# A change to a kernel

A Trainium2 kernel in Tile. Each change is traced through the code before it is run; then its result is given, and at the end why.

## The inputs

From the reference program:

~~~python
D_MODEL = 1024
BATCH = 1
SEQ = 256
DEPTH = 1
D_MIX = D_MODEL
MLSTM_HEADS = 4
MLSTM_DQK = D_MODEL // 16
MLSTM_DV = D_MODEL // 8
GDN_HEADS = 4
GDN_DK = D_MODEL // 8
GDN_DV = D_MODEL // 8
CONV_K = 4
CHUNK = 64
GATE_SOFTCAP = 15.0
ML_QK = MLSTM_HEADS * MLSTM_DQK
ML_V = MLSTM_HEADS * MLSTM_DV
GD_QK = GDN_HEADS * GDN_DK
GD_V = GDN_HEADS * GDN_DV
SPLIT_SIZES = (ML_QK, ML_QK, ML_V, ML_V, MLSTM_HEADS, MLSTM_HEADS,
               GD_QK, GD_QK, GD_V, GD_V, GDN_HEADS, GDN_HEADS)
SPLIT_OFFSETS = tuple(int(o) for o in np.cumsum(SPLIT_SIZES)[:-1])
D_IN_PROJ = int(sum(SPLIT_SIZES))
N_MEM = 256
XA_HEADS = 4
XA_DH = D_MODEL // XA_HEADS
N_EXPERTS = 32
TOP_K = 4
D_EXPERT = D_MODEL
SWIGLU_LIMIT = 7.0
SWIGLU_ALPHA = 1.702
MOE_BLOCK = 256
DEEPNORM_ALPHA = (2.0 * DEPTH) ** 0.25
DEEPNORM_BETA = (8.0 * DEPTH) ** -0.25
LN_EPS = 1e-5
NORM_EPS = 1e-6
kernel_name = 'hybrid_mlstm_gdn_memxattn_moe_deepnorm'
~~~

The reference program's inputs, by name, type and shape:

~~~text
x: float32 [1, 256, 1024]
mem: float32 [1, 256, 1024]
w_in: float32 [1, 1024, 3600]
mlstm_b_i: float32 [1, 4]
mlstm_b_f: float32 [1, 4]
mlstm_norm_w: float32 [1, 512]
gdn_conv_w: float32 [1, 4, 1536]
gdn_a_log: float32 [1, 4]
gdn_dt_bias: float32 [1, 4]
gdn_norm_w: float32 [1, 128]
w_out: float32 [1, 1024, 1024]
ln1_g: float32 [1, 1024]
ln1_b: float32 [1, 1024]
xa_wq: float32 [1, 1024, 1024]
xa_wk: float32 [1, 1024, 1024]
xa_wv: float32 [1, 1024, 1024]
xa_wo: float32 [1, 1024, 1024]
ln2_g: float32 [1, 1024]
ln2_b: float32 [1, 1024]
router_w: float32 [1, 1024, 32]
router_b: float32 [1, 32]
exp_w_gu: float32 [1, 32, 1024, 2048]
exp_b_gu: float32 [1, 32, 2048]
exp_w_down: float32 [1, 32, 1024, 1024]
exp_b_down: float32 [1, 32, 1024]
ln3_g: float32 [1, 1024]
ln3_b: float32 [1, 1024]
~~~

## The kernel

This version passes the check below. Parts that the changes do not touch are left out, as marked.

~~~python
import math
from contextlib import ExitStack
import concourse.bass as bass
import concourse.tile as tile
from concourse import mybir
from concourse.masks import make_identity
from concourse._compat import with_exitstack
F32 = mybir.dt.float32
F32R = mybir.dt.float32r
BF16 = mybir.dt.bfloat16
I32 = mybir.dt.int32
U32 = mybir.dt.uint32
AF = mybir.ActivationFunctionType
ALU = mybir.AluOpType
AX = mybir.AxisListType
P = 128
D = 1024
KT = 8
T = 256
NH = 4
NE = 32
SLOTS = 64
ALPHA = 2.0 ** 0.25
LN_EPS = 1e-5
NORM_EPS = 1e-6
BIG = 1.0e30
OFF = 10000.0
RSQRT_MAGIC = 1597463007.0
C_MLQ, C_MLK, C_MLV, C_MLO = 0, 256, 512, 1024
C_IF, C_GQ, C_GK, C_GV, C_GZ, C_BA = 1536, 1544, 2056, 2568, 3080, 3592
RINGS = (6, 5, 6)
@with_exitstack
def kernel_body(
# ... lines 34 to 36 left out
    gdn_norm_w, w_out, ln1_g, ln1_b, xa_wq, xa_wk, xa_wv, xa_wo, ln2_g, ln2_b,
    router_w, router_b, exp_w_gu, exp_b_gu, exp_w_down, exp_b_down, ln3_g, ln3_b,
    out,
    dbg=None,
    n_experts=NE,
    slots=SLOTS,
):
    nc = tc.nc
    dbg = dbg or {}
    cst = ctx.enter_context(tc.tile_pool(name="cst", bufs=1, side="left"))
    psp = ctx.enter_context(tc.tile_pool(name="psp", bufs=8, space=bass.MemoryType.PSUM))
    def psum(name):
        return psp.tile([P, 512], F32, tag="ps", name=name)
    def tap(name, ap, sl):
        if name in dbg:
            nc.sync.dma_start(dbg[name][sl], ap)
    ident = cst.tile([P, P], F32, tag="ident", name="ident")
    make_identity(nc, ident)
    rings = [ctx.enter_context(tc.tile_pool(name="ring0", bufs=RINGS[0], side="left"))]
    def chunk(name, r=0):
        return rings[r].tile([P, 2048], F32, tag=f"w{r}", name=name)
    com = ctx.enter_context(tc.tile_pool(name="com", bufs=1, side="left"))
    cw_s = ExitStack()
    cw = cw_s.enter_context(tc.tile_pool(name="cw", bufs=1, side="left"))
    mix_s = ExitStack()
    mix = mix_s.enter_context(tc.tile_pool(name="mix", bufs=1, side="right"))
    def ct(shape, tag, dtype=F32, name=None, bufs=None):
        return com.tile(shape, dtype, tag=tag, name=name or tag, bufs=bufs)
    def wt(shape, tag, dtype=F32, name=None, bufs=None):
        return cw.tile(shape, dtype, tag=tag, name=name or tag, bufs=bufs)
    def ft(shape, tag, dtype=F32, name=None, bufs=None):
        return mix.tile(shape, dtype, tag=tag, name=name or tag, bufs=bufs)
    x_sb = [ct([P, D], f"x{c}") for c in range(2)]
    for c in range(2):
        nc.sync.dma_start(x_sb[c], x[0, c * P:(c + 1) * P, :])
    gst = ft([P, KT, 16], "gst")
    nc.scalar.dma_start(gst[:, :, 0:8], w_in[0, :, C_IF:C_IF + 8].rearrange("(k p) c -> p k c", p=P))
    nc.scalar.dma_start(gst[:, :, 8:16], w_in[0, :, C_BA:C_BA + 8].rearrange("(k p) c -> p k c", p=P))
# ... lines 75 to 84 left out
    gnw = ft([P, P], "gnw")
    nc.scalar.dma_start(gnw, gdn_norm_w.to_broadcast([P, P]))
    mnw = ft([P, 512], "mnw")
    nc.scalar.dma_start(mnw, mlstm_norm_w.to_broadcast([P, 512]))
    def w_block(src, c0, name):
        tv = chunk(name).rearrange("p (k c) -> p k c", k=KT)
        nc.sync.dma_start(tv, src[0, :, c0:c0 + 256].rearrange("(k p) c -> p k c", p=P))
        return tv
    def split_block(tv):
        his, los = [], []
        for hf in range(2):
            hi = wt([P, 4, 256], "whi", F32R, bufs=3)
            lo = wt([P, 4, 256], "wlo", F32R, bufs=3)
            nc.scalar.activation(hi, tv[:, hf * 4:hf * 4 + 4, :], AF.Copy)
            nc.vector.tensor_sub(lo, tv[:, hf * 4:hf * 4 + 4, :], hi)
            his.append(hi)
            los.append(lo)
        return (lambda k, a, b: his[k // 4][:, k % 4, a:b]), (lambda k, a, b: los[k // 4][:, k % 4, a:b])
    def mm3(o, lh, ll, rh, rl, first, last):
        nc.tensor.matmul(o, lh, rh, start=first, stop=False)
        nc.tensor.matmul(o, lh, rl, start=False, stop=False)
        nc.tensor.matmul(o, ll, rh, start=False, stop=last)
    def proj_feat(o, wsp, j, xs):
        wh, wl = wsp
        for k in range(KT):
            mm3(o, wh(k, j * P, j * P + P), wl(k, j * P, j * P + P),
                xs[0][:, k, :], xs[1][:, k, :], k == 0, k == KT - 1)
    def proj_tok(o, wsp, c, xs):
        wh, wl = wsp
        for k in range(KT):
            mm3(o, xs[0][:, k, c * P:c * P + P], xs[1][:, k, c * P:c * P + P],
                wh(k, 0, 256), wl(k, 0, 256), k == 0, k == KT - 1)
    def transpose_split(src, c, xs):
        for q in range(2):
            ps = psum("ps_tr")
            pv = ps.rearrange("p (k t) -> p k t", k=4)
            for i in range(4):
                k = q * 4 + i
                nc.tensor.transpose(pv[:, i, :], src[:, k * P:k * P + P], ident)
            nc.scalar.activation(xs[0][:, q * 4:q * 4 + 4, c * P:c * P + P], pv, AF.Copy)
            nc.vector.tensor_sub(xs[1][:, q * 4:q * 4 + 4, c * P:c * P + P], pv,
                                 xs[0][:, q * 4:q * 4 + 4, c * P:c * P + P])
    def xs_pair(tag="xt"):
        return (ct([P, KT, T], tag + "h", F32R), ct([P, KT, T], tag + "l", F32R))
    def rsqrt(o, a, t):
        nc.vector.tensor_scalar(t.bitcast(I32), a.bitcast(I32), 1, None, ALU.logical_shift_right)
        nc.vector.tensor_scalar(o.bitcast(I32), t.bitcast(I32), -1.0, RSQRT_MAGIC, ALU.mult, ALU.add)
        for _ in range(3):
            nc.vector.tensor_tensor(t, o, o, ALU.mult)
            nc.vector.tensor_tensor(t, t, a, ALU.mult)
            nc.vector.tensor_scalar(t, t, -0.5, 1.5, ALU.mult, ALU.add)
            nc.vector.tensor_tensor(o, o, t, ALU.mult)
    def v4(a):
        return a.rearrange("p (h s) -> p h s", h=NH)
    def bc4(m):
        return m.unsqueeze(1).to_broadcast([P, NH, P])
    xs = xs_pair()
    for c in range(2):
        transpose_split(x_sb[c], c, xs)
    gpad = wt([P, KT, P], "whi", F32, "gpad", bufs=3)
    nc.gpsimd.memset(gpad, 0.0)
    for (dst, s) in ((0, 4), (32, 12), (64, 0), (96, 8)):
        nc.gpsimd.tensor_copy(gpad[:, :, dst:dst + 4], gst[:, :, s:s + 4])
    gph = wt([P, KT, P], "whi", F32R, "gph", bufs=3)
    gpl = wt([P, KT, P], "wlo", F32R, "gpl", bufs=3)
    nc.scalar.activation(gph, gpad, AF.Copy)
    nc.vector.tensor_sub(gpl, gpad, gph)
    ps_cv = psum("ps_cv")
    nc.tensor.transpose(ps_cv[:, 0:48], cvr, ident[0:48, 0:48])
    convw = ft([P, 4, 12], "convw")
    nc.vector.tensor_scalar(convw.rearrange("p j b -> p (j b)"), ps_cv[:, 0:48], 0.5, None, ALU.mult)
    ps_g = psum("ps_g")
    for k in range(KT):
        mm3(ps_g[:, 0:T], gph[:, k, :], gpl[:, k, :], xs[0][:, k, :], xs[1][:, k, :], k == 0, k == KT - 1)
    b15 = ft([P, 1], "b15")
    nc.vector.tensor_scalar(b15, bcol, 1.0 / 15.0, None, ALU.mult)
# ... lines 161 to 169 left out
    RA = ft([64, T], "RA")
    RD = ft([64, T], "RD")
    RB = ft([32, T], "RB")
    RC = ft([64, P], "RC")
# ... lines 174 to 187 left out
    nc.vector.tensor_tensor(r_t, r_t, r_e, ALU.subtract)
    nc.vector.scalar_tensor_tensor(r_t, r_f, 0.0, r_t, ALU.max, ALU.add)
    nc.vector.tensor_scalar(r_t, r_t, sgn, None, ALU.mult)
    cum = ft([64, T], "cum")
# ... lines 192 to 196 left out
    nc.vector.scalar_tensor_tensor(RA[0:32], r_i, 15.0, cum[0:32], ALU.mult, ALU.subtract)
    nc.vector.tensor_tensor_scan(RD[0:32, 0:P], ones_r[0:32], RA[0:32, 0:P], 0.0, ALU.mult, ALU.max)
    cmi = ft([32, 1], "cmi")
    nc.vector.tensor_tensor(cmi, RD[0:32, P - 1:P], cum[0:32, P - 1:P], ALU.add)
    nc.vector.tensor_tensor_scan(RD[0:32, P:T], ones_r[0:32], RA[0:32, P:T], cmi, ALU.mult, ALU.max)
    nc.vector.tensor_tensor(RB, RD[0:32], cum[0:32], ALU.add)
    nc.vector.tensor_scalar(RC[0:32], RA[0:32, 0:P], cum[0:32, P - 1:P], None, ALU.add)
    ps_c = psum("ps_c")
    for c in range(2):
        cs = slice(c * P, c * P + P)
        nc.tensor.transpose(ps_c[:, c * 160:c * 160 + 64], RA[:, cs], ident[0:64, 0:64])
        nc.tensor.transpose(ps_c[:, c * 160 + 64:c * 160 + 128], RD[:, cs], ident[0:64, 0:64])
        nc.tensor.transpose(ps_c[:, c * 160 + 128:c * 160 + 160], RB[:, cs], ident[0:32, 0:32])
    nc.tensor.transpose(ps_c[:, 320:384], RC, ident[0:64, 0:64])
    gc = ft([P, 384], "gcols")
    nc.vector.tensor_copy(gc, ps_c[:, 0:384])
# ... lines 213 to 223 left out
    nc.scalar.activation(eg1, gcum_c[1], AF.Exp)
    ti = ft([P, P], "r_f", I32, "ti")
    si = ft([P, P], "r_w", I32, "si")
    nc.gpsimd.iota(ti, pattern=[[0, P]], base=0, channel_multiplier=1)
    nc.gpsimd.iota(si, pattern=[[1, P]], base=0, channel_multiplier=0)
# ... lines 229 to 233 left out
    for lv in range(7):
        b = float(2 ** lv)
        m = ft([P, P], f"mask{lv}")
        nc.vector.tensor_scalar(m, xf, b, None, ALU.is_ge)
# ... lines 238 to 252 left out
    def conv_silu(ps, blk, o):
        y = ft([P, T], "cv_y", bufs=2)
        s = ft([P, T], "cv_s", bufs=2)
        nc.vector.tensor_scalar(y, ps, convw[:, 3, blk:blk + 1], None, ALU.mult)
        for sh in range(1, 4):
            nc.vector.scalar_tensor_tensor(y[:, sh:T], ps[:, 0:T - sh], convw[:, 3 - sh, blk:blk + 1], y[:, sh:T],
                                           ALU.mult, ALU.add)
        nc.scalar.activation(s, y, AF.Tanh)
        nc.vector.scalar_tensor_tensor(o, s, 1.0, y, ALU.add, ALU.mult)
    ps_q2 = None
    for (c0, blk0, kind) in ((C_GK, 4, "k"), (C_GV, 8, "v"), (C_GQ, 0, "q")):
        for hp in range(2):
            wsp = split_block(w_block(w_in, c0 + hp * 256, f"wg{kind}{hp}"))
            for j in range(2):
                h = hp * 2 + j
                ps = psum("ps_p")
                proj_feat(ps[:, 0:T], wsp, j, xs)
                if kind == "k":
                    conv_silu(ps[:, 0:T], blk0 + h, kT[h])
                    pt = psum("ps_t")
                    nc.tensor.transpose(pt[:, 0:P], kT[h][:, 0:P], ident)
                    nc.vector.tensor_scalar(k0[:, h, :], pt[:, 0:P], kend[:, h:h + 1], None, ALU.mult)
                elif kind == "q":
                    conv_silu(ps[:, 0:T], blk0 + h, qT[h])
                    sq = ft([P, T], "cv_s", name="sq", bufs=2)
                    nc.gpsimd.tensor_tensor(sq, qT[h], qT[h], ALU.mult)
                    if ps_q2 is None:
                        ps_q2 = psum("ps_q2")
                    nc.tensor.matmul(ps_q2[h * 32:h * 32 + 32, 0:T], ones_c, sq, start=True, stop=True)
                else:
# ... lines 283 to 285 left out
                    for c in range(2):
                        nc.tensor.transpose(pt[:, c * P:c * P + P], y[:, c * P:c * P + P], ident)
                    for c in range(2):
                        nc.scalar.activation(bv[c][:, h, :], pt[:, c * P:c * P + P], AF.Copy)
# ... lines 290 to 292 left out
    for c in range(2):
        nc.tensor.transpose(pt[:, c * P:c * P + P], q2[:, c * P:c * P + P], ident)
    rq = ft([P, 2, NH], "rq")
    rqa = ft([P, 2, NH], "rqa")
    rqt = ft([P, 2, NH], "rqt")
    nc.vector.tensor_scalar(rqa, pt[:, 0:T].rearrange("p (c h r) -> p c h r", c=2, h=NH)[:, :, :, 0],
                            NORM_EPS, float(P), ALU.add, ALU.mult)
    rsqrt(rq, rqa, rqt)
    rk = ft([P, 2, NH], "rk")
    rkt = ft([P, 2, NH], "rkt")
    QD, Nm = [], []
    qe = ft([P, NH, P], "qe")
    du_l, dl_l, pk_l = [], [], []
    for c in range(2):
        cs = slice(c * P, c * P + P)
        pg = psum("ps_gb")
        for h in range(NH):
            nc.tensor.matmul(pg[:, h * P:h * P + P], ident[0:64, 32 + h:33 + h].to_broadcast([64, P]), RD[:, cs],
                             start=True, stop=True)
        dl = ft([P, NH, P], f"n{c}", name="dl")
        du = ft([P, NH, P], f"qd{c}", name="du")
        for h in range(NH):
            gh = gcum_c[c][:, h:h + 1]
            nc.vector.scalar_tensor_tensor(du[:, h, :], pg[:, h * P:h * P + P], gh, up_neg, ALU.subtract, ALU.add)
            nc.vector.scalar_tensor_tensor(dl[:, h, :], pg[:, h * P:h * P + P], gh, low_neg, ALU.subtract, ALU.subtract)
        nc.scalar.activation(du, du, AF.Exp)
        nc.scalar.activation(dl, dl, AF.Exp, scale=-1.0)
# ... lines 320 to 323 left out
    for c in range(2):
# ... lines 325 to 330 left out
        for h in range(NH):
            nc.vector.scalar_tensor_tensor(jk, pk[:, h * P:h * P + P], 1.0, ident, ALU.mult, ALU.mult,
                                           accum_out=ssq[:, c, h:h + 1])
    nc.vector.tensor_scalar(ssq, ssq, NORM_EPS, None, ALU.add)
# ... lines 335 to 339 left out
    for c in range(2):
# ... lines 341 to 344 left out
        Nm.append(n)
    rsqrt(rk, ssq, rkt)
    for c in range(2):
        nc.vector.tensor_tensor(rk[:, c, :], rk[:, c, :], beta_c[c], ALU.mult)
    nbeg = ft([P, NH], "nbeg")
    nc.vector.scalar_tensor_tensor(nbeg, br2[:, 1, :], -1.0, eg1, ALU.mult, ALU.mult)
    for c in range(2):
        for h in range(NH):
            nc.gpsimd.tensor_scalar(bv[c][:, h, :], bv[c][:, h, :], rk[:, c, h:h + 1], None, ALU.mult)
    tms, ums = [], []
    for c in range(2):
# ... lines 356 to 359 left out
        nc.gpsimd.tensor_tensor(no, n, bc4(masks[0]), ALU.mult)
        nc.vector.tensor_tensor(tm, bc4(ident), no, ALU.subtract)
        pw = psum("ps_w")
        for h in range(NH):
            nc.tensor.transpose(pw[:, h * P:h * P + P], no[:, h, :], ident)
        nc.vector.tensor_tensor(um, bc4(ident), v4(pw), ALU.subtract)
        tms.append(tm)
        ums.append(um)
# ... lines 368 to 425 left out
    for h in range(NH):
        nc.tensor.matmul(po[:, h * P:h * P + P], qe[:, h, :], s1[:, h, :], start=True, stop=False)
        nc.tensor.matmul(po[:, h * P:h * P + P], QD[1][:, h, :], vn1[:, h, :], start=False, stop=True)
    o_ps.append(po)
    def head_out(c, po_h, dn, gate, col0, hs):
        k = len(hs)
        ss = ft([P, 4], "ho_s", bufs=2)
        f2 = ft([P, 4], "ho_f", bufs=2)
# ... lines 434 to 483 left out
    for hp in range(2):
# ... lines 485 to 487 left out
        for j in range(2):
            h = hp * 2 + j
            rows = slice(j * 64, j * 64 + 64)
            cm = pcm[:, j * T:j * T + T]
            nc.tensor.matmul(cm, ident[0:64, h:h + 1].to_broadcast([64, P]), RD, start=True, stop=True)
            pst = psum("ps_st")
            nc.tensor.matmul(pst[:, 0:T], mkT[rows, hp, 0:P], mqT[rows, hp, :], start=True, stop=True)
# ... lines 495 to 501 left out
            nc.tensor.matmul(pov[0][:, j, :], sd[:, 0, :], mv[0][:, h, :], start=True, stop=True)
            nc.tensor.matmul(pov[1][:, j, :], sd[:, 1, :], mv[0][:, h, :], start=True, stop=False)
            nc.tensor.matmul(pov[1][:, j, :], sd[:, 2, :], mv[1][:, h, :], start=False, stop=True)
        for c in range(2):
            dn = ft([P, 2], "dn", bufs=2)
            d1 = pov[c][:, :, P:P + 1].rearrange("p h o -> p (h o)")
            nc.vector.tensor_scalar(dn, d1, -1.0, None, ALU.mult)
            nc.vector.tensor_tensor(dn, dn, d1, ALU.max)
            nc.vector.tensor_tensor(dn, dn, em[c][:, hp * 2:hp * 2 + 2], ALU.max)
            nc.vector.reciprocal(dn, dn)
            head_out(c, lambda i: pov[c][:, i, 0:P], dn, og[c], 0, (hp * 2, hp * 2 + 1))
    for c in range(2):
        tap("mixed", mixed[c], slice(c * P, c * P + P))
    ms = xs_pair()
    for c in range(2):
        transpose_split(mixed[c], c, ms)
    mix_s.close()
    def bcast(src, tag):
        t = ct([P, D], tag)
        nc.scalar.dma_start(t, src.to_broadcast([P, D]))
        return t
    def layer_norm(pre, g, b, o, add_eng=None):
        st = ct([P, 2, 6], "ln_st", bufs=2)
        mv_ = ct([P, 2], "ln_mv", bufs=2)
        va = ct([P, 1], "ln_va", bufs=2)
        rs = ct([P, 1], "ln_rs", bufs=2)
        rt = ct([P, 1], "ln_rt", bufs=2)
        for q in range(2):
            nc.vector.bn_stats(st[:, q, :], pre[:, q * 512:q * 512 + 512])
        nc.vector.bn_aggr(mv_, st.rearrange("p a b -> p (a b)"))
        nc.vector.tensor_scalar(va, mv_[:, 1:2], LN_EPS, None, ALU.add)
        rsqrt(rs, va, rt)
        nc.vector.tensor_scalar(o, pre, mv_[:, 0:1], rs, ALU.subtract, ALU.mult)
        nc.vector.tensor_tensor(o, o, g, ALU.mult)
        (add_eng or nc.gpsimd).tensor_tensor(o, o, b, ALU.add)
    g_b = bcast(ln1_g, "lng")
    b_b = bcast(ln1_b, "lnb")
    for j in range(4):
        wsp = split_block(w_block(w_out, j * 256, f"wout{j}"))
        for c in range(2):
            ps = psum("ps_p")
            proj_tok(ps[:, 0:T], wsp, c, ms)
            js = slice(j * 256, j * 256 + 256)
            nc.vector.scalar_tensor_tensor(x_sb[c][:, js], x_sb[c][:, js], ALPHA, ps[:, 0:T], ALU.mult, ALU.add)
    for c in range(2):
        layer_norm(x_sb[c], g_b, b_b, x_sb[c], nc.vector)
        tap("x1", x_sb[c], slice(c * P, c * P + P))
    rings.append(ctx.enter_context(tc.tile_pool(name="ring1", bufs=RINGS[1], side="right", reuse_waits="tile")))
    att_s = ExitStack()
    att = att_s.enter_context(tc.tile_pool(name="att", bufs=1, side="right"))
    def at(shape, tag, dtype=F32, name=None, bufs=None):
        return att.tile(shape, dtype, tag=tag, name=name or tag, bufs=bufs)
    kTm = at([P, KT, T], "kTm")
    vm = [at([P, D], f"vm{c}") for c in range(2)]
    mem_sb = chunk("mem").rearrange("p (c f) -> p c f", c=2)
    nc.sync.dma_start(mem_sb, mem[0].rearrange("(c p) f -> p c f", p=P))
    mts = (at([P, KT, T], "mth", F32R), at([P, KT, T], "mtl", F32R))
    for c in range(2):
        transpose_split(mem_sb[:, c, :], c, mts)
    for j in range(4):
        wsp = split_block(w_block(xa_wk, j * 256, f"wk{j}"))
        for i in range(2):
            ps = psum("ps_p")
            proj_feat(ps[:, 0:T], wsp, i, mts)
            nc.scalar.activation(kTm[:, j * 2 + i, :], ps[:, 0:T], AF.Copy)
    for j in range(4):
        wsp = split_block(w_block(xa_wv, j * 256, f"wvm{j}"))
        for c in range(2):
            ps = psum("ps_p")
            proj_tok(ps[:, 0:T], wsp, c, mts)
            nc.scalar.activation(vm[c][:, j * 256:j * 256 + 256], ps[:, 0:T], AF.Copy)
    xs1 = xs_pair()
    for c in range(2):
        transpose_split(x_sb[c], c, xs1)
    qTm = at([P, KT, T], "mth", name="qTm")
    oth = (wt([P, KT, T], "mixed", F32R, "oth"), wt([P, KT, T], "otl", F32R))
    for h in range(NH):
        wsp = split_block(w_block(xa_wq, h * 256, f"wq{h}"))
        for i in range(2):
            ps = psum("ps_p")
            proj_feat(ps[:, 0:T], wsp, i, xs1)
            nc.scalar.activation(qTm[:, h * 2 + i, :], ps[:, 0:T], AF.Copy)
        ps_s = psum("ps_s")
        pr = at([P, 2, T], "pr", bufs=2)
        mx = at([P, 2], "sm_m", bufs=2)
        sm = at([P, 2], "sm_s", bufs=2)
        for c in range(2):
            for i in range(2):
                nc.tensor.matmul(ps_s[:, c * T:c * T + T], qTm[:, h * 2 + i, c * P:c * P + P], kTm[:, h * 2 + i, :],
                                 start=(i == 0), stop=(i == 1))
        nc.vector.tensor_reduce(mx, ps_s.rearrange("p (c m) -> p c m", c=2), AX.X, ALU.max)
        nc.vector.tensor_scalar(mx, mx, -1.0 / 16.0, None, ALU.mult)
        for c in range(2):
            nc.scalar.activation(pr[:, c, :], ps_s[:, c * T:c * T + T], AF.Exp, bias=mx[:, c:c + 1], scale=1.0 / 16.0,
                                 accum_out=sm[:, c:c + 1])
        nc.vector.reciprocal(sm, sm)
        for c in range(2):
            nc.vector.tensor_scalar(pr[:, c, :], pr[:, c, :], sm[:, c:c + 1], None, ALU.mult)
        pt = psum("ps_t")
        ptv = pt.rearrange("p (m t) -> p m t", m=2)
        for c in range(2):
            for m in range(2):
                nc.tensor.transpose(ptv[:, m, c * P:c * P + P], pr[:, c, m * P:m * P + P], ident)
        pT = at([P, 2, T], "pT", bufs=2)
        nc.scalar.activation(pT, ptv, AF.Copy)
        po = psum("ps_o")
        pov = po.rearrange("p (i t) -> p i t", i=2)
        for i in range(2):
            f = h * 2 + i
            for m in range(2):
                nc.tensor.matmul(pov[:, i, :], vm[m][:, f * P:f * P + P], pT[:, m, :], start=(m == 0), stop=(m == 1))
        nc.scalar.activation(oth[0][:, h * 2:h * 2 + 2, :], pov, AF.Copy)
        nc.vector.tensor_sub(oth[1][:, h * 2:h * 2 + 2, :], pov, oth[0][:, h * 2:h * 2 + 2, :])
    att_s.close()
    g_b = bcast(ln2_g, "lng")
    b_b = bcast(ln2_b, "lnb")
    for j in range(4):
        wsp = split_block(w_block(xa_wo, j * 256, f"wxo{j}"))
        for c in range(2):
            ps = psum("ps_p")
            proj_tok(ps[:, 0:T], wsp, c, oth)
            js = slice(j * 256, j * 256 + 256)
            nc.vector.scalar_tensor_tensor(x_sb[c][:, js], x_sb[c][:, js], ALPHA, ps[:, 0:T], ALU.mult, ALU.add)
    for c in range(2):
        layer_norm(x_sb[c], g_b, b_b, x_sb[c], nc.vector)
        tap("x2", x_sb[c], slice(c * P, c * P + P))
    cw_s.close()
    moe = ctx.enter_context(tc.tile_pool(name="moe", bufs=1, side="left"))
    rings.append(ctx.enter_context(tc.tile_pool(name="ring2", bufs=RINGS[2], side="right", reuse_waits="tile")))
    def mt(shape, tag, dtype=F32, name=None, bufs=None):
        return moe.tile(shape, dtype, tag=tag, name=name or tag, bufs=bufs)
    rw = mt([P, KT, NE], "rw")
    nc.scalar.dma_start(rw, router_w[0].rearrange("(k p) e -> p k e", p=P))
    rb = mt([P, NE], "rb")
    nc.scalar.dma_start(rb, router_b.to_broadcast([P, NE]))
    bgu = mt([P, 512], "bgu")
    nc.scalar.dma_start(bgu, exp_b_gu[0].rearrange("e (q f) -> (e q) f", f=512))
    bdn = mt([64, 512], "bdn")
    for h in range(2):
        nc.scalar.dma_start(bdn[h * 32:h * 32 + 32, :], exp_b_down[0, :, h * 512:h * 512 + 512])
    iom = mt([P, P], "iom")
    nc.gpsimd.iota(iom, pattern=[[0, 2], [1, SLOTS]], base=int(-OFF), channel_multiplier=0,
                   allow_small_or_imprecise_dtypes=True)
    ioe = mt([P, NE], "ioe")
    nc.gpsimd.iota(ioe, pattern=[[1, NE]], base=0, channel_multiplier=0, allow_small_or_imprecise_dtypes=True)
    before = mt([P, P], "before", BF16)
    ones_b = mt([P, P], "ones_b", BF16)
    nc.gpsimd.memset(before, 1.0)
    nc.gpsimd.memset(ones_b, 1.0)
    nc.gpsimd.affine_select(before, before, pattern=[[1, P]], compare_op=ALU.is_gt, fill=0.0, base=0, channel_multiplier=-1)
    idal = mt([P, P], "idal")
    nc.gpsimd.tensor_scalar(idal, ident, ALPHA, None, ALU.mult)
    xb = [[mt([P, D], f"xb{i}_{c}", BF16) for c in range(2)] for i in range(3)]
    G = mt([P, 2, 2, NE], "G")
    Gh = mt([P, 2, NE], "Gh")
    sel = mt([P, 2, NE], "sel", BF16)
    rank = mt([P, 2, NE], "rank")
    x2Tt = ct([P, 2, KT, P], "xth", name="x2Tt")
    x2T = [x2Tt[:, c] for c in range(2)]
    for c in range(2):
        for q in range(2):
            ps = psum("ps_tr")
            pv = ps.rearrange("p (k t) -> p k t", k=4)
            for i in range(4):
                k = q * 4 + i
                nc.tensor.transpose(pv[:, i, :], x_sb[c][:, k * P:k * P + P], ident)
            nc.scalar.activation(x2T[c][:, q * 4:q * 4 + 4, :], pv, AF.Copy)
        pl = psum("ps_l")
        for k in range(KT):
            nc.tensor.matmul(pl[:, 0:NE], x2T[c][:, k, :], rw[:, k, :], start=(k == 0), stop=(k == KT - 1))
        lg = mt([P, NE], "lg", bufs=2)
        nc.vector.tensor_tensor(lg, pl[:, 0:NE], rb, ALU.add)
        tap("lg", lg, slice(c * P, c * P + P))
        v8 = mt([P, 8], "v8", bufs=2)
        i8 = mt([P, 8], "i8", U32, bufs=2)
        f8 = mt([P, 8], "f8", bufs=2)
        nc.vector.max(v8, lg)
        nc.vector.max_index(i8, v8, lg)
        nc.vector.tensor_copy(f8, i8)
        eq = mt([P, NE, 4], "eq", bufs=2)
        nc.vector.tensor_tensor(eq, ioe.unsqueeze(2).to_broadcast([P, NE, 4]),
                                f8[:, 0:4].unsqueeze(1).to_broadcast([P, NE, 4]), ALU.is_equal)
        sf = mt([P, NE], "sf", bufs=2)
        nc.vector.tensor_reduce(sf, eq, AX.X, ALU.add)
        nc.vector.tensor_copy(sel[:, c, :], sf)
        pr_ = psum("ps_r")
        nc.tensor.matmul(pr_[:, 0:NE], before, sel[:, c, :], start=True, stop=(c == 0))
        if c == 1:
            nc.tensor.matmul(pr_[:, 0:NE], ones_b, sel[:, 0, :], start=False, stop=True)
        nc.vector.scalar_tensor_tensor(rank[:, c, :], sf, -OFF, pr_[:, 0:NE], ALU.mult, ALU.add)
        nm = mt([P, 1], "nm", bufs=2)
        g4 = mt([P, 4], "g4", bufs=2)
        gs = mt([P, 1], "gs", bufs=2)
        nc.vector.tensor_scalar(nm, v8[:, 0:1], -1.0, None, ALU.mult)
        nc.scalar.activation(g4, v8[:, 0:4], AF.Exp, bias=nm, accum_out=gs)
        nc.vector.reciprocal(gs, gs)
        nc.vector.tensor_scalar(g4, g4, gs, None, ALU.mult)
        nc.vector.tensor_tensor(eq, eq, g4.unsqueeze(1).to_broadcast([P, NE, 4]), ALU.mult)
        nc.vector.tensor_reduce(G[:, c, 0, :], eq, AX.X, ALU.add)
        nc.vector.tensor_copy(G[:, c, 1, :], G[:, c, 0, :])
        nc.vector.tensor_scalar(Gh[:, c, :], G[:, c, 0, :], 0.5, None, ALU.mult)
    r1t = ct([P, 2, D], "xtl", name="r1t")
    for c in range(2):
        r1 = r1t[:, c, :]
        nc.scalar.activation(xb[0][c], x_sb[c], AF.Copy)
        nc.vector.tensor_sub(r1, x_sb[c], xb[0][c])
        nc.scalar.activation(xb[1][c], r1, AF.Copy)
        nc.vector.tensor_sub(xb[2][c], r1, xb[1][c])
    acc = [[psum(f"acc{c}{h}") for h in range(2)] for c in range(2)]
    pgt = psum("ps_gt")
    for c in range(2):
        nc.tensor.transpose(pgt[0:64, c * P:c * P + P], G[:, c].rearrange("p a e -> p (a e)"), ident)
    GT = mt([64, T], "GT")
    nc.vector.tensor_copy(GT, pgt[0:64, 0:T])
    for c in range(2):
        for h in range(2):
            nc.tensor.matmul(acc[c][h], idal, x_sb[c][:, h * 512:h * 512 + 512], start=True, stop=False,
                             skip_group_check=True)
            nc.tensor.matmul(acc[c][h], GT[h * 32:h * 32 + 32, c * P:c * P + P], bdn[h * 32:h * 32 + 32, :],
                             start=False, stop=False, skip_group_check=True)
    xe_t = ct([P, 2, KT, SLOTS], "lng", name="xe_t")
    aT_t = ct([P, 2, 4, P], "lnb", name="aT_t")
    glu_t = ct([P, 4, 512], "xth", name="glu_t")
    lin_t = ct([P, 4, 512], "xtl", name="lin_t")
    slot_of = [r for r in range(3) for _ in range(RINGS[r])]
    n_chunk = [0]
    def w_chunk(src, name):
        t = chunk(name, slot_of[n_chunk[0] % len(slot_of)])
        n_chunk[0] += 1
        nc.sync.dma_start(t if len(src.shape) == 2 else t.rearrange("p (k f) -> p k f", k=2), src)
        return t
    def load_gu(e):
        return [w_chunk(exp_w_gu[0, e, k * P:k * P + P, :], f"gu{e}_{k}") for k in range(KT)]
    def load_dn(e):
        return [w_chunk(exp_w_down[0, e, i * 256:i * 256 + 256, :].rearrange("(k p) f -> p k f", p=P), f"dn{e}_{i}")
                for i in range(4)]
    def gather(e):
        oh = mt([P, 2, SLOTS], "oh", BF16, bufs=2)
        for c in range(2):
            nc.vector.tensor_scalar(oh[:, c, :], iom[:, 0:SLOTS], rank[:, c, e:e + 1], None, ALU.is_equal)
        ps = psum("ps_x")
        pv = ps.rearrange("p (k s) -> p k s", k=KT)
        for k in range(KT):
            for i in range(3):
                for c in range(2):
                    nc.tensor.matmul(pv[:, k, :], xb[i][c][:, k * P:k * P + P], oh[:, c, :],
                                     start=(i == 0 and c == 0), stop=(i == 2 and c == 1))
        xe = xe_t[:, e % 2]
        nc.scalar.activation(xe, pv, AF.Copy)
        return xe
    def scatter_weights(e):
        og_ = mt([P, 2, P], "ohg", bufs=2)
        for c in range(2):
            nc.vector.tensor_scalar(og_[:, c, :], iom, rank[:, c, e:e + 1], Gh[:, c, e:e + 1], ALU.is_equal, ALU.mult)
        ps = psum("ps_gp")
        for c in range(2):
            nc.tensor.transpose(ps[:, c * P:c * P + P], og_[:, c, :], ident)
        gp = mt([P, T], "gp", bufs=3)
        nc.vector.tensor_copy(gp, ps[:, 0:T])
        return gp
    def gate_up(e, xe, w):
        pgu = [psum("ps_glu"), psum("ps_lin")]
        for i in range(2):
            for h in range(2):
                q = i * 2 + h
                nc.tensor.matmul(pgu[i][h * 64:h * 64 + 64, :], ident[:, 4 * e + q:4 * e + q + 1].to_broadcast([P, 64]), bgu,
                                 start=True, stop=False, skip_group_check=True)
        for k in range(KT):
            for i in range(2):
                for h in range(2):
                    c0 = i * 1024 + h * 512
                    nc.tensor.matmul(pgu[i][h * 64:h * 64 + 64, :], xe[:, k, :], w[k][:, c0:c0 + 512],
                                     start=False, stop=(k == KT - 1), skip_group_check=True)
        gl = glu_t[:, e % 2, :]
        th = glu_t[:, 2 + e % 2, :]
        li = lin_t[:, e % 2, :]
        nc.vector.tensor_scalar(gl, pgu[0], 7.0, None, ALU.min)
        nc.scalar.activation(th, gl, AF.Tanh, scale=0.851)
        nc.vector.tensor_scalar(li, pgu[1], 7.0, -7.0, ALU.min, ALU.max)
        nc.vector.scalar_tensor_tensor(li, li, 1.0, gl, ALU.add, ALU.mult)
        nc.vector.scalar_tensor_tensor(li, th, 1.0, li, ALU.add, ALU.mult)
        ps = psum("ps_at")
        pv = ps.rearrange("p (c s) -> p c s", c=4)
        for c in range(4):
            nc.tensor.transpose(pv[:, c, :], li[:, c * P:c * P + P], ident)
        aT = aT_t[:, e % 2]
        nc.scalar.activation(aT, pv, AF.Copy)
        return aT
    def down(e, aT, w, gp, last):
        py = psum("ps_y")
        for kt in range(KT):
            h, c = kt // 4, kt % 4
            for o in range(2):
                nc.tensor.matmul(py[o * 64:o * 64 + 64, :], aT[:, c, h * 64:h * 64 + 64],
                                 w[kt // 2][:, (kt % 2) * 1024 + o * 512:(kt % 2) * 1024 + o * 512 + 512],
                                 start=(kt == 0), stop=(kt == KT - 1), skip_group_check=True)
        y = lin_t[:, 2 + e % 2, :]
        nc.vector.tensor_copy(y, py)
        for c in range(2):
            for h in range(2):
                nc.tensor.matmul(acc[c][h], gp[h * 64:h * 64 + 64, c * P:c * P + P], y[h * 64:h * 64 + 64, :],
                                 start=False, stop=last, skip_group_check=True)
    xe = gather(0)
    prev = None
    for e in range(n_experts):
        wg = load_gu(e)
        if prev is not None:
            wd = load_dn(e - 1)
        gp = scatter_weights(e)
        aT = gate_up(e, xe, wg)
        if e + 1 < n_experts:
            xe = gather(e + 1)
        if prev is not None:
            down(e - 1, prev[0], wd, prev[1], False)
        prev = (aT, gp)
    wd = load_dn(n_experts - 1)
    gb3 = rings[0].tile([P, 2, D], F32, tag="w0", name="gb3")
    nc.scalar.dma_start(gb3[:, 0, :], ln3_g.to_broadcast([P, D]))
    nc.scalar.dma_start(gb3[:, 1, :], ln3_b.to_broadcast([P, D]))
    down(n_experts - 1, prev[0], wd, prev[1], True)
    for c in range(2):
        st = mt([P, 2, 6], "l3s", bufs=2)
        mv_ = mt([P, 2], "l3m", bufs=2)
        va = mt([P, 1], "l3v", bufs=2)
        rs = mt([P, 1], "l3r", bufs=2)
        rt = mt([P, 1], "l3t", bufs=2)
        o = mt([P, D], "l3o", bufs=2)
        for h in range(2):
            nc.vector.bn_stats(st[:, h, :], acc[c][h])
        nc.vector.bn_aggr(mv_, st.rearrange("p a b -> p (a b)"))
        nc.vector.tensor_scalar(va, mv_[:, 1:2], LN_EPS, None, ALU.add)
        rsqrt(rs, va, rt)
        for h in range(2):
            hs = slice(h * 512, h * 512 + 512)
            nc.vector.tensor_scalar(o[:, hs], acc[c][h], mv_[:, 0:1], rs, ALU.subtract, ALU.mult)
            nc.vector.tensor_tensor(o[:, hs], o[:, hs], gb3[:, 0, hs], ALU.mult)
            nc.vector.tensor_tensor(o[:, hs], o[:, hs], gb3[:, 1, hs], ALU.add)
            nc.sync.dma_start(out[0, c * P:c * P + P, hs], o[:, hs])
_INS = ['x', 'mem', 'w_in', 'mlstm_b_i', 'mlstm_b_f', 'mlstm_norm_w', 'gdn_conv_w', 'gdn_a_log', 'gdn_dt_bias',
        'gdn_norm_w', 'w_out', 'ln1_g', 'ln1_b', 'xa_wq', 'xa_wk', 'xa_wv', 'xa_wo', 'ln2_g', 'ln2_b',
        'router_w', 'router_b', 'exp_w_gu', 'exp_b_gu', 'exp_w_down', 'exp_b_down', 'ln3_g', 'ln3_b']
_OUTS = [((1, 256, 1024), 'float32')]
def kernel(**inputs):
    import numpy as _np
    import concourse.bacc as _bacc
    import concourse.tile as _tile
    from concourse import mybir as _mybir
    from concourse.bass_utils import run_bass_kernel_spmd as _run
    nc = _bacc.Bacc("TRN2", target_bir_lowering=False, num_devices=1)
    arrays, args = {}, []
    for name in _INS:
        a = _np.ascontiguousarray(inputs[name])
        arrays[f"in_{name}_dram"] = a
        args.append(nc.dram_tensor(f"in_{name}_dram", a.shape, _mybir.dt.from_np(a.dtype), kind="ExternalInput").ap())
    for i, (shape, dtype) in enumerate(_OUTS):
        dt = _mybir.dt.from_np(_np.dtype(dtype))
        args.append(nc.dram_tensor(f"out_{i}_dram", shape, dt, kind="ExternalOutput").ap())
    with _tile.TileContext(nc) as tc:
        kernel_body(tc, *args)
    r = _run(nc, [arrays], core_ids=[0])
    got = tuple(r.results[0][f"out_{i}_dram"] for i in range(len(_OUTS)))
    return got[0]
~~~

## The check

Each version is built for the chip and then run in the instruction-level simulator with its race detector on. The run must end, and the outputs must be finite and agree with the reference within bounds. A version can fail by a data race, a semaphore race, a deadlock, NaN or inf, wrong values, a read of memory that it has not written, or a refusal by the build. The simulator fills memory that was never written with NaN and refuses most reads of bytes that still belong to an earlier tile. Tile gives a tile its slot at its first write; tiles of one tag take their slots in the order in which the code first writes them, while other ready work may be reordered; a deadlock over slots is found when the kernel is built. The race detector takes semaphore waits and drains, with what follows from them, as order. Queue order serves between TensorE's matmuls and transposes, except in the row-tile case below; on another engine it does not order a compute instruction's write after an earlier compute instruction's read, whatever the distance. It also counts as data races, when nothing orders them, two engines on one PSUM bank and 32-partition quadrant, reads included; two matmuls from different row tiles of one tiling mode into one bank and quadrant; and two Pool instructions in which different Q7 cores both read or both write the same 16 partitions, the cores being counted from each operand's start partition. A wait on an engine's compute instruction covers its earlier compute instructions. Most reads of SBUF or PSUM bytes last written under another tensor's name are refused, padding included.

## Change 1, to the kernel above

~~~diff
--- before.py
+++ after.py
@@ -700,6 +700,14 @@
         nc.vector.tensor_reduce(G[:, c, 0, :], eq, AX.X, ALU.add)
         nc.vector.tensor_copy(G[:, c, 1, :], G[:, c, 0, :])
         nc.vector.tensor_scalar(Gh[:, c, :], G[:, c, 0, :], 0.5, None, ALU.mult)
+    pcn = psum("ps_cn")
+    for c in range(2):
+        nc.tensor.matmul(pcn[0:1, 0:NE], ones_b[:, 0:1], sel[:, c, :], start=(c == 0), stop=(c == 1))
+    cnt = mt([1, 1], "cnt")
+    cnt_i = mt([1, 1], "cnt_i", I32)
+    nc.vector.tensor_reduce(cnt, pcn[0:1, 0:NE], AX.X, ALU.max)
+    nc.vector.tensor_copy(cnt_i, cnt)
+    cnt_v = nc.values_load(cnt_i, min_val=0, max_val=T)
     r1t = ct([P, 2, D], "xtl", name="r1t")
     for c in range(2):
         r1 = r1t[:, c, :]
@@ -725,9 +733,11 @@
     lin_t = ct([P, 4, 512], "xtl", name="lin_t")
     slot_of = [r for r in range(3) for _ in range(RINGS[r])]
     n_chunk = [0]
-    def w_chunk(src, name):
-        t = chunk(name, slot_of[n_chunk[0] % len(slot_of)])
-        n_chunk[0] += 1
+    def w_chunk(src, name, r=None):
+        if r is None:
+            r = slot_of[n_chunk[0] % len(slot_of)]
+            n_chunk[0] += 1
+        t = chunk(name, r)
         nc.sync.dma_start(t if len(src.shape) == 2 else t.rearrange("p (k f) -> p k f", k=2), src)
         return t
     def load_gu(e):
@@ -735,10 +745,10 @@
     def load_dn(e):
         return [w_chunk(exp_w_down[0, e, i * 256:i * 256 + 256, :].rearrange("(k p) f -> p k f", p=P), f"dn{e}_{i}")
                 for i in range(4)]
-    def gather(e):
+    def gather(rk, b):
         oh = mt([P, 2, SLOTS], "oh", BF16, bufs=2)
         for c in range(2):
-            nc.vector.tensor_scalar(oh[:, c, :], iom[:, 0:SLOTS], rank[:, c, e:e + 1], None, ALU.is_equal)
+            nc.vector.tensor_scalar(oh[:, c, :], iom[:, 0:SLOTS], rk[c], None, ALU.is_equal)
         ps = psum("ps_x")
         pv = ps.rearrange("p (k s) -> p k s", k=KT)
         for k in range(KT):
@@ -746,25 +756,25 @@
                 for c in range(2):
                     nc.tensor.matmul(pv[:, k, :], xb[i][c][:, k * P:k * P + P], oh[:, c, :],
                                      start=(i == 0 and c == 0), stop=(i == 2 and c == 1))
-        xe = xe_t[:, e % 2]
+        xe = xe_t[:, b]
         nc.scalar.activation(xe, pv, AF.Copy)
         return xe
-    def scatter_weights(e):
+    def scatter_weights(rk, gh):
         og_ = mt([P, 2, P], "ohg", bufs=2)
         for c in range(2):
-            nc.vector.tensor_scalar(og_[:, c, :], iom, rank[:, c, e:e + 1], Gh[:, c, e:e + 1], ALU.is_equal, ALU.mult)
+            nc.vector.tensor_scalar(og_[:, c, :], iom, rk[c], gh[c], ALU.is_equal, ALU.mult)
         ps = psum("ps_gp")
         for c in range(2):
             nc.tensor.transpose(ps[:, c * P:c * P + P], og_[:, c, :], ident)
         gp = mt([P, T], "gp", bufs=3)
         nc.vector.tensor_copy(gp, ps[:, 0:T])
         return gp
-    def gate_up(e, xe, w):
+    def gate_up(bsel, xe, w, b):
         pgu = [psum("ps_glu"), psum("ps_lin")]
         for i in range(2):
             for h in range(2):
                 q = i * 2 + h
-                nc.tensor.matmul(pgu[i][h * 64:h * 64 + 64, :], ident[:, 4 * e + q:4 * e + q + 1].to_broadcast([P, 64]), bgu,
+                nc.tensor.matmul(pgu[i][h * 64:h * 64 + 64, :], bsel[:, q:q + 1].to_broadcast([P, 64]), bgu,
                                  start=True, stop=False, skip_group_check=True)
         for k in range(KT):
             for i in range(2):
@@ -772,9 +782,9 @@
                     c0 = i * 1024 + h * 512
                     nc.tensor.matmul(pgu[i][h * 64:h * 64 + 64, :], xe[:, k, :], w[k][:, c0:c0 + 512],
                                      start=False, stop=(k == KT - 1), skip_group_check=True)
-        gl = glu_t[:, e % 2, :]
-        th = glu_t[:, 2 + e % 2, :]
-        li = lin_t[:, e % 2, :]
+        gl = glu_t[:, b, :]
+        th = glu_t[:, 2 + b, :]
+        li = lin_t[:, b, :]
         nc.vector.tensor_scalar(gl, pgu[0], 7.0, None, ALU.min)
         nc.scalar.activation(th, gl, AF.Tanh, scale=0.851)
         nc.vector.tensor_scalar(li, pgu[1], 7.0, -7.0, ALU.min, ALU.max)
@@ -784,10 +794,10 @@
         pv = ps.rearrange("p (c s) -> p c s", c=4)
         for c in range(4):
             nc.tensor.transpose(pv[:, c, :], li[:, c * P:c * P + P], ident)
-        aT = aT_t[:, e % 2]
+        aT = aT_t[:, b]
         nc.scalar.activation(aT, pv, AF.Copy)
         return aT
-    def down(e, aT, w, gp, last):
+    def down(aT, w, gp, last, b):
         py = psum("ps_y")
         for kt in range(KT):
             h, c = kt // 4, kt % 4
@@ -795,30 +805,56 @@
                 nc.tensor.matmul(py[o * 64:o * 64 + 64, :], aT[:, c, h * 64:h * 64 + 64],
                                  w[kt // 2][:, (kt % 2) * 1024 + o * 512:(kt % 2) * 1024 + o * 512 + 512],
                                  start=(kt == 0), stop=(kt == KT - 1), skip_group_check=True)
-        y = lin_t[:, 2 + e % 2, :]
+        y = lin_t[:, 2 + b, :]
         nc.vector.tensor_copy(y, py)
         for c in range(2):
             for h in range(2):
                 nc.tensor.matmul(acc[c][h], gp[h * 64:h * 64 + 64, c * P:c * P + P], y[h * 64:h * 64 + 64, :],
                                  start=False, stop=last, skip_group_check=True)
-    xe = gather(0)
+    def cols(a, e):
+        return [a[:, c, e:e + 1] for c in range(2)]
+    xe = gather(cols(rank, 0), 0)
     prev = None
     for e in range(n_experts):
+        b = e % 2
         wg = load_gu(e)
         if prev is not None:
             wd = load_dn(e - 1)
-        gp = scatter_weights(e)
-        aT = gate_up(e, xe, wg)
+        gp = scatter_weights(cols(rank, e), cols(Gh, e))
+        aT = gate_up(ident[:, 4 * e:4 * e + 4], xe, wg, b)
         if e + 1 < n_experts:
-            xe = gather(e + 1)
+            xe = gather(cols(rank, e + 1), 1 - b)
         if prev is not None:
-            down(e - 1, prev[0], wd, prev[1], False)
+            down(prev[0], wd, prev[1], False, 1 - b)
         prev = (aT, gp)
     wd = load_dn(n_experts - 1)
     gb3 = rings[0].tile([P, 2, D], F32, tag="w0", name="gb3")
     nc.scalar.dma_start(gb3[:, 0, :], ln3_g.to_broadcast([P, D]))
     nc.scalar.dma_start(gb3[:, 1, :], ln3_b.to_broadcast([P, D]))
-    down(n_experts - 1, prev[0], wd, prev[1], True)
+    taken = [slot_of[(n_chunk[0] - 1 - i) % len(slot_of)] for i in range(4)] + [0]
+    spare = [r for r in range(3) for _ in range(RINGS[r] - taken.count(r))]
+    with tc.If(cnt_v > SLOTS):
+        with tc.For_i(0, n_experts) as e:
+            wg2 = [w_chunk(exp_w_gu[0, bass.ds(e, 1), k * P:k * P + P, :].rearrange("o p f -> (o p) f"), f"ov_gu{k}", spare[k])
+                   for k in range(KT)]
+            wd2 = [w_chunk(exp_w_down[0, bass.ds(e, 1), i * 256:i * 256 + 256, :].rearrange("o (k p) f -> p (o k) f", p=P),
+                           f"ov_dn{i}", spare[KT + i]) for i in range(4)]
+            rk0 = mt([P, 2], "ov_rk0")
+            gh0 = mt([P, 2], "ov_gh0")
+            bs0 = mt([P, 4], "ov_bs0")
+            for c in range(2):
+                nc.vector.tensor_copy(rk0[:, c:c + 1], rank[:, c, bass.ds(e, 1)])
+                nc.vector.tensor_copy(gh0[:, c:c + 1], Gh[:, c, bass.ds(e, 1)])
+            nc.vector.tensor_copy(bs0, ident[:, bass.ds(e * 4, 4)])
+            for rnd in range(1, T // SLOTS):
+                rk_ = mt([P, 2], "ov_rk")
+                nc.vector.tensor_scalar(rk_, rk0, -float(rnd * SLOTS), None, ALU.add)
+                rkc = [rk_[:, c:c + 1] for c in range(2)]
+                gp2 = scatter_weights(rkc, [gh0[:, c:c + 1] for c in range(2)])
+                b2 = 1 - (n_experts - 1) % 2
+                aT2 = gate_up(bs0, gather(rkc, b2), wg2, b2)
+                down(aT2, wd2, gp2, False, b2)
+    down(prev[0], wd, prev[1], True, (n_experts - 1) % 2)
     for c in range(2):
         st = mt([P, 2, 6], "l3s", bufs=2)
         mv_ = mt([P, 2], "l3m", bufs=2)
~~~

### Trace

1. The hunks, in order.
- Hunk 1: new PSUM tile `pcn` (tag "ps"), two matmuls into `pcn[0:1, 0:NE]`, tiles `cnt` and `cnt_i` in `moe`, and `cnt_v = nc.values_load(cnt_i, ...)`.
- Hunk 2: `w_chunk` takes an optional ring `r`, which bypasses `n_chunk`.
- Hunks 3 to 5: `gather`, `scatter_weights`, `gate_up` and `down` take column APs and a buffer index `b` in place of `e`.
- Hunk 6: the main loop uses the new signatures. A `tc.If(cnt_v > SLOTS)` holding a `tc.For_i(0, n_experts)` stands before the last `down`. It touches tags w0, w1, w2, "oh", "ohg", "gp", "ps", the new tags "ov_*", the half `b2` of `xe_t`, `glu_t`, `lin_t`, `aT_t`, and `acc`.

2. Count matmuls. `ones_b[:, 0:1]` is [128,1] bf16 and `sel[:, c, :]` is [128,32] bf16, so the output is [1,32] fp32 at partition 0. Both `sel` halves are written by `tensor_copy(sel[:, c, :], sf)` in the loop above. `start=(c == 0)` opens the only group in the bank. The reduce reads exactly `pcn[0:1, 0:NE]`, the columns written. `cnt` is at most 256, exact in fp32 and I32. `pcn` is last read before `acc` takes its four banks.

3. Main loop parity. Old: `gather(e + 1)` used `(e+1) % 2`; new `1 - b` with `b = e % 2`. At e=0 both give 1, at e=15 both give 0. At e=31 no gather runs. Old `down(e - 1)` used `2 + (e-1) % 2`; new `2 + (1 - b)`: e=1 gives 2, e=16 gives 3, e=31 gives 2, the same. `bsel[:, q:q+1]` of `ident[:, 4e:4e+4]` is column 4e+q. The last `down` gets 31 % 2 = 1. The straight-line part computes what it did before.

4. Ring slots across the If. Total chunks: 32×8 + 32×4 = 384. `slot_of` has 17 entries: indices 0-5 ring 0, 6-10 ring 1, 11-16 ring 2. The last four chunks are numbers 383, 382, 381, 380; 383 = 22×17 + 9, so indices 9, 8, 7, 6, all ring 1. `taken = [1,1,1,1,0]`. `spare` = five 0s, one 1, six 2s, twelve entries, which matches `spare[0..7]` and `spare[8..11]`. Do the slots suffice? Live across the block: `wd` (4 of ring 1's 5), `gb3` (1 of ring 0's 6). Inside: 5 + 1 + 6 tiles live for the whole loop body. Ring 0 is 6 of 6, ring 1 is 5 of 5, ring 2 is 6 of 6. The other slots were held by gu31 (372-379, indices 15, 16, 0-5) and dn30 in code order: load_gu(31) precedes load_dn(30), so gu31 is 368-375 and dn30 is 376-379. All of those are read by `gate_up` and `down` before the If, so their release does not depend on anything after it. The count fits with no slot to spare.

5. Tag "gp", bufs=3. `prev[1]` (expert 31) stays live across the block; each `gp2` is read by its own `down` in the same round. Two slots rotate over three rounds, and round 3 needs only round 1's release. "oh" and "ohg" (bufs=2) have nothing live outside. `rk_` has one buffer: round 2's write follows round 1's reads in `scatter_weights` and `gather`, which need nothing from round 2.

6. PSUM, 8 banks. `acc` holds 4. One round takes ps_gp (read at once into `gp`), ps_x (read into `xe`), ps_glu and ps_lin together, ps_at, ps_y. At most two must be live together; four are free. The writes into `acc[c][h]` from h=0 and h=1 row tiles go to different tiles, so different banks. Does the open group on `acc` survive? The first_mm matmuls inside the loop hit other banks; the Trainium skill, "PSUM — Partial Sum Buffer", states that first_mm clears bits only in the bank of its output. The loop's `start=False, stop=False` adds, and the final `down` closes the group.

7. Does the block overwrite what the last `down` needs? `b2 = 1 - 31 % 2 = 0`. The block writes `xe_t[:,0]`, `glu_t[:,0]`, `glu_t[:,2]`, `lin_t[:,0]`, `lin_t[:,2]`, `aT_t[:,0]`. The last `down` reads `prev[0] = aT_t[:,1]` and writes `lin_t[:,3]`. The ranges are disjoint.

8. Overflow values. `iom` holds -10000 + s for s in 0..63, twice. A chosen token has `rank` = r - 10000; an unchosen one has r ≥ 0. Round rnd compares r - 10000 - 64·rnd with s - 10000, so s = r - 64·rnd: round 1 covers ranks 64-127, round 2 128-191, round 3 192-255. An unchosen token gives at least -192, never near -10000. Empty slots produce finite rows from the bias, and `gp2` is zero there. The condition: ranks run to cnt-1, so overflow begins at cnt = 65, which `cnt_v > 64` catches. The mean load is 256×4/32 = 32. The old kernel drops ranks from 64 up and still passes, which points to cnt ≤ 64 and a skipped block; if taken, the rounds add the right terms.

9. New operands in the loop. `rank[:, c, bass.ds(e, 1)]` and `ident[:, bass.ds(e * 4, 4)]` are fp32 SBUF reads at a register offset along the free dimension; e=0 gives columns 0-3, e=31 gives 124-127 of 128. The copies into `rk0`, `gh0`, `bs0` make the pointer scalars and the stationary operand static. `rk0` and `gh0` have both columns written before any read. The DRAM slices have e ≤ 31; `"o (k p) f -> p (o k) f"` gives [128,2,1024], three dimensions, so `w_chunk` uses the `k=2` view. Both `tensor_scalar` pointer scalars are fp32, the same dtype.

10. Reads after a skipped block. The last `down` reads `aT_t[:,1]`, `wd`, `prev[1]`; the norm reads `acc` and `gb3`. All are written outside the If and keep their slots, `wd` and `gb3` by step 4. No tile first written inside is read outside.

11. The register load. `cnt_i` is written by VectorE and read by `values_load`. The Trainium skill does not say how that load is ordered; the printed line passes the tile itself, so Tile sees a read after the `tensor_copy`. New SBUF tags add a handful of padded small tiles to `moe`.

12. Weighing. No printed line gives a certain fault. The riskiest new access is the twelve chunk loads inside the If, which need every free ring slot while `wd` and `gb3` stay live; `spare = [r for r in range(3) for _ in range(RINGS[r] - taken.count(r))]` closes it at 5, 1 and 6. The residual risks are a build refusal over the nested If and For_i with register-offset operands, then a slot deadlock at build if the scheduler hands out slots across the block boundary unfavourably. The forecast is a pass.

Verdict before the run: it passes the check (chance of passing: 62 in 100).

### Result

The version deadlocked.

~~~text
DeadlockException: Deadlock detected!
Tile gp_8767 (needed by I-8714, BassTileConditionalBlock from kernel.py::836) is waiting for a slot of tag 'gp' (without tag= or offset=, a tile's tag is its name) of pool 'moe' (bufs=3); only 1 of that tag's slots is held (by gp_8630), but this control-flow block can't start until as many are free as its body uses.
If the tiles on a line above must be live at the same time, raise bufs= for their tag or give some of them another tag.
  line 895, in kernel: with _tile.TileContext(nc) as tc:
~~~

## Why change 1 failed

Another version passed the same check. Against the failing version:

~~~diff
--- before.py
+++ after.py
@@ -759,14 +759,14 @@
         xe = xe_t[:, b]
         nc.scalar.activation(xe, pv, AF.Copy)
         return xe
-    def scatter_weights(rk, gh):
+    def scatter_weights(rk, gh, tag="gp", bufs=2):
         og_ = mt([P, 2, P], "ohg", bufs=2)
         for c in range(2):
             nc.vector.tensor_scalar(og_[:, c, :], iom, rk[c], gh[c], ALU.is_equal, ALU.mult)
         ps = psum("ps_gp")
         for c in range(2):
             nc.tensor.transpose(ps[:, c * P:c * P + P], og_[:, c, :], ident)
-        gp = mt([P, T], "gp", bufs=3)
+        gp = mt([P, T], tag, name="gp", bufs=bufs)
         nc.vector.tensor_copy(gp, ps[:, 0:T])
         return gp
     def gate_up(bsel, xe, w, b):
@@ -850,7 +850,7 @@
                 rk_ = mt([P, 2], "ov_rk")
                 nc.vector.tensor_scalar(rk_, rk0, -float(rnd * SLOTS), None, ALU.add)
                 rkc = [rk_[:, c:c + 1] for c in range(2)]
-                gp2 = scatter_weights(rkc, [gh0[:, c:c + 1] for c in range(2)])
+                gp2 = scatter_weights(rkc, [gh0[:, c:c + 1] for c in range(2)], "ov_gp", 1)
                 b2 = 1 - (n_experts - 1) % 2
                 aT2 = gate_up(bs0, gather(rkc, b2), wg2, b2)
                 down(aT2, wd2, gp2, False, b2)
~~~

The build reports a slot deadlock on tag "gp" of pool `moe` (bufs=3). The rule comes from the message: a control-flow block cannot start until as many slots of a tag are free as its body uses.

`for rnd in range(1, T // SLOTS)` unrolls to three rounds. Each calls `scatter_weights`, which allocates `gp = mt([P, T], "gp", bufs=3)`, so the body has three "gp" tiles. One slot is held by gp_8630. It must be expert 31's `prev[1]`, the only "gp" tile from outside the block with a reader after it: `down(prev[0], wd, prev[1], True, ...)`. Two slots are free and the block still waits, so its body counts for all three. The block waits for gp_8630's release, and that release waits for a `down` behind the block.

The same allocation stood in the passing kernel, where no control-flow block existed and each `gp` was released by the next trip's `down`, the last by the `down` after the loop.

The repair passes `"ov_gp", 1` inside the block, a tag of which nothing outside holds a slot. This cures the cycle. One slot serves three rounds there, so the demand is not simply the number of tiles in the body; how the build forms it is not printed. The main loop drops to bufs=2, enough for `prev[1]` and the new `gp`.

The exception is raised in `kernel` itself while Tile builds it.

On a chip. The build stops while the instructions are being ordered, so no program exists and nothing reaches a chip.

The trace in hindsight. Step 5 went wrong: "Two slots rotate over three rounds, and round 3 needs only round 1's release." It noted that `prev[1]` stays live across the block, then assumed without checking that slots are handed out inside a `tc.If` one tile at a time, as in straight-line code. The printed code showed three "gp" tiles in the body, bufs=3, and one slot held until the `down` after the block. Tile schedules an If as one discrete unit, which made that count suspect. Step 4 applied this entry count to the rings; "gp" did not get it.

Step 4's first chunk numbers (372-379) were wrong; its correction to 368-375 and 376-379 holds. The indices given with them were not corrected: gu31 has 11-16, 0 and 1, and dn30 has 2-5. Ring 1's spare slot (index 10) last went to chunk 367, of dn29, which step 4 leaves out; it too is read before the If. Step 1 miscounted the hunks: there are seven, `down` changes in hunks 6 and 7, and the main loop and the `tc.If` are in hunk 7. Step 6 counted two live PSUM banks, while the body has 18 "ps" tiles and `acc` holds four of eight slots; the passing version keeps these lines and builds. Step 12 ranked a slot deadlock last and tied it to no tag.

To carry over. When code moves inside `tc.If` or `tc.For_i`, count for each pool tag the tiles the unrolled body allocates against bufs minus the tiles read after the block. A tag shared with such a tile can deadlock at build even where rotation would suffice in straight-line code. The count is a warning and not the exact rule: "ps" has 18 tiles in the body against four free slots, and the passing version builds.
